# A change to a kernel

A Trainium2 kernel in raw Bass. Each change is traced through the code before it is run; then its result is given, and at the end why.

## The inputs

From the reference program:

~~~python
D_MODEL = 1024
BATCH = 1
SEQ = 512
DEPTH = 1
HEAD_DIM = 64
ATTN_SCALE = HEAD_DIM ** -0.5
SWA_Q_HEADS = 8
SWA_KV_HEADS = 2
SWA_GROUP = SWA_Q_HEADS // SWA_KV_HEADS
SWA_WINDOW = 128
SWA_BLOCK = 128
MOBA_HEADS = 8
MOBA_BLOCK = 256
MOBA_TOPK = 3
MOBA_Q_CHUNK = 32
NUM_BUCKETS = 32
MAX_EXACT = NUM_BUCKETS // 2
MAX_DISTANCE = 2048
N_ATTN_HEADS = SWA_Q_HEADS + MOBA_HEADS
SWA_Q_W = SWA_Q_HEADS * HEAD_DIM
SWA_KV_W = SWA_KV_HEADS * HEAD_DIM
MOBA_W = MOBA_HEADS * HEAD_DIM
N_BRANCHES = 2
IN_WIDTHS = (SWA_Q_W, SWA_KV_W, SWA_KV_W, MOBA_W, MOBA_W, MOBA_W, D_MODEL, D_MODEL)
IN_TOTAL = SWA_Q_W + 2 * SWA_KV_W + 3 * MOBA_W + N_BRANCHES * D_MODEL
D_FF = 4 * D_MODEL
N_MOD = 6
RMS_EPS = 1e-6
DEPTH_2 = 2
CHUNK = 64
N_A = DEPTH_2 // 2
N_B = DEPTH_2 - N_A
CONV_WIDTH = 3
N_HEADS = 16
HEAD_DIM_2 = D_MODEL // N_HEADS
D_FF_2 = -(-8 * D_MODEL // (3 * 256)) * 256
Q_BLOCK = 128
LN_EPS = 1e-5
DEEPNORM_ALPHA = (2.0 * DEPTH_2) ** 0.25
def setup_inputs(seed=0):
    out = dict(first_inputs(seed))
    for name, value in second_inputs(seed + 1).items():
        if name != "x":
            out[name + "_2"] = value
    return out
def setup_inputs(seed=0):
    import zlib
    import numpy as np
    out = dict(_drawn_inputs(seed))
    spreads = {}
    factors = {'norm1_g': 8.0,
     'norm2_g': 3.367,
     'attn_sinks': 64.0,
     'final_g': 2.922,
     'b_ada_2': 4.093,
     'w_ada_kv_2': 2.913,
     'b_ada_kv_2': 8.0,
     'w_k_2': 5.517,
     'w_f_2': 8.0,
     'b_f_2': 8.0,
     'attn_w_q_2': 5.52}
    for name, (base, spread) in spreads.items():
        noise = np.random.default_rng([zlib.crc32(name.encode()), seed]).standard_normal(out[name].shape)
        drawn = base * np.exp(spread * noise) if base else spread * noise
        out[name] = __import__('jax').numpy.asarray(drawn.astype(out[name].dtype))
    for name, factor in factors.items():
        out[name] = (out[name] * factor).astype(out[name].dtype)
    return out
~~~

## The kernel

This version passes the check below. Parts that the changes do not touch are left out, as marked.

~~~python
import math
from contextlib import ExitStack
import numpy as np
import concourse.bass as bass
from concourse import mybir
F = mybir.dt.float32
R = mybir.dt.float32r
ALU = mybir.AluOpType
ACT = mybir.ActivationFunctionType
P = 128
T = 512
D = 1024
KT = D // P
# ... lines 14 to 19 left out
NW = 2
NRAW = 2
# ... lines 22 to 26 left out
_n = 0
# ... lines 28 to 55 left out
class Signal:
    def __init__(self, sem):
        self.sem, self.n, self.at = sem, 0, {}
    def up(self, *event, by=1):
        self.n += by
        return self.also(*event, by=by)
    def also(self, *event, by=1):
        assert self.at.setdefault(event, self.n) == self.n, event
        return by
# ... lines 65 to 67 left out
    def wait_ge(self, signal, *event):
        if self.counting:
            return
        value = signal.at[event]
        if value > self.met.get(signal.sem.name, 0):
            self.met[signal.sem.name] = value
            self.eng.wait_ge(signal.sem, value)
class Counting:
    def step(self, *a, **k):
        return self
# ... lines 78 to 84 stand in the diff
def plan_b(w, c0):
    SLOTS.append(("B", w, 0, c0))
def plan_ffn2(l):
# ... lines 88 to 94 left out
        for hf in range(2):
# ... lines 96 to 123 left out
AT_FOX = len(SLOTS)
for _g in range(4):
    plan_b("w_k_2", 256 * _g)
    plan_b("w_v_2", 256 * _g)
AT_O = len(SLOTS)
# ... lines 129 to 135 stand in the diff
       "swa": ["v0", "v1", "+t0", "v2", "v3", "+t1"]}
LEAD = {"causal": [8, 8, 8, 9, 10, 11, 12, 12], "swa": [10, 11, 12, 12, 12, 13]}
# ... lines 138 to 143 left out
def job_units(job):
    kind, slot = job
# ... lines 146 to 176 left out
        for _ in range(n):
# ... lines 178 to 199 left out
    for n, kind in enumerate(kinds):
# ... lines 201 to 203 left out
        for at, step in enumerate(seq):
# ... lines 205 to 216 left out
    for _ in units:
# ... lines 218 to 230 left out
ADA = []
# ... lines 232 to 244 left out
ADA_SUMS, ADA_LOADS, ADA_REST, ADA_BUF = {}, {}, {}, {}
def stream_ada():
    nxt = ADA_STREAM
    for name, first, hold, end, rate, nbuf in ADA_PARTS:
# ... lines 249 to 266 left out
def build(nc, a, out_t, scratch):
    with ExitStack() as ctx:
        names = [0]
        def sb(stack, shape, dt):
            names[0] += 1
            return stack.enter_context(nc.sbuf_tensor(f"t{names[0]}", [P] + shape, dt))
        banks = ctx.enter_context(nc.psum_tensor("ps", [P, 8 * T], F))
        psum = [banks[:, T * i:T * (i + 1)] for i in range(8)]
        x_t = sb(ctx, [KT, T], F)
        raw = sb(ctx, [NRAW, 2048], F)
        WH = sb(ctx, [NW, 2048], R)
        WL = sb(ctx, [NW, 2048], R)
        H_t = sb(ctx, [2, KT, T], R)
        csb = [sb(ctx, [D], F) for _ in range(2)]
# ... lines 281 to 287 left out
        ada_mem, norm_mem = {}, {}
        def norm_memory(stack):
            m = [sb(stack, [T], F)[:, :] for _ in range(6)]
            return dict(acc=m[0], rs=m[1], sq=m[2:4], tm=m[4:6], s=m[4], dsum=m[5])
# ... lines 292 to 332 left out
        with ExitStack() as ph:
            Q2 = sb(ph, [16, T], R)
            with ExitStack() as inner:
                KVt = sb(inner, [12288], R)
                pt2 = sb(inner, [2, 1280], R)
                QF = [sb(inner, [T], R) for _ in range(2)]
# ... lines 339 to 348 stand in the diff
        def halves(t):
            return t[:, 0, :, :], t[:, 1, :, :]
# ... lines 351 to 357 left out
        X = [x_t[:, k, :] for k in range(KT)]
        HH = halves(H_t)
# ... lines 360 to 362 left out
        blocks = [slice(i * P, (i + 1) * P) for i in range(4)]
# ... lines 364 to 378 left out
        def v_view(b):
            return b[:, 4096:6144].rearrange("p (s t n) -> p s t n", s=2, t=4)
# ... lines 381 to 386 stand in the diff
            return vec[:, VCOL[name] + 8 * l:VCOL[name] + 8 * l + 8]
        def mcol(v, k):
            return mods[:, v * 8 + k:v * 8 + k + 1]
        def slot_view(t, n):
            kt, w = SHAPE[SLOTS[n][0]]
            return t[:, n % NW, :].rearrange("p (kt n) -> p kt n", kt=kt)
        V0, V1 = 6, 12
        def head1(h):
            if h < 8:
                t, g = h // 2, h // 4
                kv = KV1[0]
                return dict(kind="swa", sink=small[:, h:h + 1], q=Qa[:, h, :], qt=("qa", t),
# ... lines 399 to 401 left out
                            r0=64 * (h % 2), s0=64 * g, table=h, width=256)
# ... lines 403 to 438 left out
        def signals(text):
            return [Signal(ctx.enter_context(nc.semaphore(n))) for n in text.split()]
        mm, = signals("matmul_group_done")
        raw_in = signals("raw0_landed raw1_landed")
# ... lines 443 to 446 left out
        cst_in, vec_in, sink_in, bf_in, tab_in, hot_in, wf_in = signals(
            "consts_landed vecs_landed sinks_landed bf_landed table_landed hot_landed wf_landed")
        rows_out, skew_a, skew_b, keep_out, out_done = signals(
            "bias_rows_stored skew0_stored skew1_stored x_kept out_stored")
        keep_in = signals("x_back0 x_back1 x_back2 x_back3")
# ... lines 452 to 457 stand in the diff
        p_lo, p_sum, p_ew, p_x, p_zero, p_fox = signals(
# ... lines 459 to 465 stand in the diff
        def lows_of(name):
            return p_lo if name == "h1" else d_lo
        def slot_lo(on, n):
            on.wait_ge(w_lo_p if n in PIECED else w_lo_d, "slot", n)
# ... lines 470 to 476 left out
        def program_pe(pe, on):
            slot, freed = [0], {}
            def take(kind, w, r0, c0):
                n = slot[0]
                assert SLOTS[n] == (kind, w, r0, c0), (n, SLOTS[n], kind, w, r0, c0)
                slot[0] += 1
                return n
            def claim(b):
                for signal, event in freed.pop(b, ()):
                    on.wait_ge(signal, *event)
            def mm3(o, wh, wl, xh, xl, first, last):
                pe.matmul(o, wh, xh, start=first, stop=False)
                pe.matmul(o, wh, xl, start=False, stop=False)
                return pe.matmul(o, wl, xh, start=False, stop=last)
            def of_h(site):
                return lambda k: (HH[0][:, k, :], HH[1][:, k, :], [(lows_of(site), (site, k))])
            def highs_first(s, n, src, bset, name):
                hi, lo = slot_view(WH, n), slot_view(WL, n)
                for kt in range(4):
                    xh, xl, ready = src(kt)
# ... lines 497 to 507 left out
                ins.then_inc(mm.sem, mm.up("slot", n))
# ... lines 509 to 548 left out
                            ins.then_inc(mm.sem, mm.up("slot", n))
                        else:
                            mm.also("slot", n)
            def norm_shift(site, spare, signal, *event):
                claim(spare)
                on.wait_ge(signal, *event)
                pe.matmul(psum[spare][:, :], ones, X[0], start=True, stop=True).then_inc(mm.sem, mm.up(site, "shift"))
                freed[spare] = [(a_norm, (site, "shift"))]
# ... lines 557 to 577 left out
                    ins.then_inc(mm.sem, mm.up(site, "sums"))
                    claim(7)
                    pe.matmul(d[:, :], ones, m["dsum"], start=True, stop=True).then_inc(mm.sem, mm.up(site, "mean"))
# ... lines 581 to 592 left out
                    ins.then_inc(mm.sem, mm.up(site, "sums"))
# ... lines 594 to 600 left out
                ins.then_inc(mm.sem, mm.up(site, "rs"))
# ... lines 602 to 634 left out
                ins.then_inc(mm.sem, mm.up("turned", st, h, g))
# ... lines 636 to 650 left out
                pe.matmul(o, vl, ph, start=False, stop=j == 3, skip_group_check=True).then_inc(mm.sem, mm.up("sum", st, h, j))
# ... lines 652 to 794 left out
            def ffn2(l, site, AC, h, spare):
                def act_of(n):
                    return lambda k: (AC[n % 2][:, 0, k % 4, :], AC[n % 2][:, 1, k % 4, :], [(d_lo, ("act2", l, n, k % 4))])
                for f in range(5):
# ... lines 799 to 825 left out
                                    ins.then_inc(mm.sem, mm.up("dn", l, 4, i // 4, i % 4))
# ... lines 827 to 830 left out
                    gemm_a(f"gate{l}", 0, 512 * f, 2, of_h(h), 0, ("gt", l, n), lambda i, n=n: [(a_evac, ("gt", l, n, i))],
                           normed=None if f else h, mid=(lambda: norm_shift(site, spare, x_res, "dn", l, 4, 0)) if f == 4 else None)
# ... lines 833 to 850 left out
            for hf in range(2):
                gemm_a("attn_w_q_2", 0, 512 * hf, 2, lambda k: (hq[0][:, k, :], hq[1][:, k, :], [(d_lo, ("hq", k))]), hf,
                       ("q2", hf), lambda i, hf=hf: [(d_lo, ("q2", 4 * hf + i))], first=forget if hf else None,
                       normed=None if hf else "hq")
# ... lines 855 to 864 left out
            for g, banks in ((1, (0, 1)), (2, (2, 4)), (3, (6, 0))):
                n = take("B", "attn_w_o_2", 0, 256 * g)
                for i in range(2):
                    o_tile(n, 2 * g + i, range(8), banks[i])
                    if g == 1 and not i:
# ... lines 870 to 876 stand in the diff
        for g in range(4):
            kv_of[f"fk{g}"] = kv_of[f"fv{g}"] = KV2[g % 2]
        def kv_free(on, name):
            if name in ("k0", "v0"):
                on.wait_ge(mm, "sum", 1, 7, 3)
            elif name in ("fk0", "fv0"):
                on.wait_ge(mm, "end", "q")
            elif name in ("fk1", "fv1"):
                on.wait_ge(mm, "end", "q")
                on.wait_ge(d_fox, "sum rows")
            elif name in ("fk2", "fv2", "fk3", "fv3"):
                on.wait_ge(mm, "sum", 2, 4 * int(name[2]) - 5, 3)
# ... lines 889 to 916 left out
        def weights_turned(st, h, g, bank):
            kind = heads[st][h]["kind"]
            n, b0 = len(group_blocks(kind, g)) * P, TBASE[kind][TGROUPS[kind][g][0]]
            return psum[bank][:, 0:n], pts[st][:, 0, b0:b0 + n], pts[st][:, 1, b0:b0 + n]
        def turned_free(on, st, h, g):
            if h:
                last = {"causal": g, "swa": 2 * g + 1}[heads[st][h - 1]["kind"]]
                if last < 4:
                    on.wait_ge(mm, "sum", st, h - 1, last)
# ... lines 926 to 931 left out
        HALVES = {s: [(f"h{s[1]}", k) for k in range(KT)] for s in ("n1", "n2", "n3", "n4", "n6")}
        HALVES["n5"] = [("hq", k) for k in range(KT)] + [("h5", k) for k in range(KT)]
        HALVES_OF = {"hq": hq}
# ... lines 935 to 940 stand in the diff
        HIDDEN = {c: at for at, c in enumerate(chunks())}
        LAST_POOL = [5, 6, 7]
        LAST_ORDER = [0, 1, 5, 2, 6, 3, 4, 7]
        last_g, last_b = vec8("ln2_g_2", 1), vec8("ln2_b_2", 1)
        def program_act(act, on):
            slot = [0]
            def convert(n):
                on.wait_ge(raw_in[n % NRAW], "landed", n)
                if n >= NW:
                    on.wait_ge(mm, "slot", n - NW)
                act.activation(WH[:, n % NW, :], raw[:, n % NRAW, :], ACT.Copy).then_inc(w_hi.sem, w_hi.up("slot", n))
# ... lines 952 to 956 left out
                act.activation(WH[:, n % NW, s], raw[:, n % NRAW, s], ACT.Copy).then_inc(w_hi.sem, w_hi.up("slot", n, c))
            def take(count):
                for _ in range(count):
                    slot[0] += 1
                    if slot[0] < len(SLOTS) and slot[0] not in PIECED:
                        convert(slot[0])
            def square(site, k, signal, *event):
                m = norm_mem[site]
                if k == 5:
                    act.activation(cols[:, 4:5], rmse, ACT.Sqrt)
                on.wait_ge(signal, *event)
                if k >= 3:
                    on.wait_ge(d_norm, "acc", site, k - 2)
                dst = m["sq"][(k - 1) % 2] if k else m["acc"]
                act.activation(dst, X[k], ACT.Square).then_inc(a_norm.sem, a_norm.up(site, "sq", k))
# ... lines 972 to 981 left out
            def shift(site, spare):
                on.wait_ge(mm, site, "shift")
                act.activation(norm_mem[site]["s"], psum[spare][:, :], ACT.Copy, scale=8.0).then_inc(
                    a_norm.sem, a_norm.up(site, "shift"))
# ... lines 986 to 1024 left out
                    act.activation(sg_b[k], psum[bank][:, :], ACT.Copy).then_inc(a_evac.sem, a_evac.up("gate", k))
# ... lines 1026 to 1160 left out
                        a_norm.sem, a_norm.up("silu", 1))
# ... lines 1162 to 1202 left out
                            a_evac.sem, a_evac.up("gt", l, n, i))
# ... lines 1204 to 1209 left out
                            a_hi.sem, a_hi.up("act2", l, n, i))
# ... lines 1211 to 1277 left out
            for g in (2, 3):
                if g == 3:
                    take(1)
                for k in (2 * g, 2 * g + 1):
                    square("n6", k, x_res, "op", k)
# ... lines 1283 to 1290 stand in the diff
            on.wait_ge(vec_in, "landed")
            for k in LAST_ORDER[:-1]:
                if k in LAST_POOL:
                    on.wait_ge(p_x, "n7", "times", k)
                else:
                    on.wait_ge(d_norm, "n7", "times", k)
                act.activation(X[k], X[k], ACT.Identity, bias=last_b[:, k:k + 1], scale=last_g[:, k:k + 1]).then_inc(
                    a_norm.sem, a_norm.up("n7", "scaled", k))
        def program_dve(dve, on):
            slot = [0]
            def convert(n):
                on.wait_ge(w_hi, "slot", n)
                dve.tensor_tensor(WL[:, n % NW, :], raw[:, n % NRAW, :], WH[:, n % NW, :].bitcast(F), ALU.subtract).then_inc(
                    w_lo_d.sem, w_lo_d.up("slot", n))
# ... lines 1305 to 1315 left out
                ins.then_inc(d_ada.sem, d_ada.up("sum", j))
# ... lines 1317 to 1319 left out
            def take(count, sums=True):
                for _ in range(count):
                    n = slot[0]
                    slot[0] += 1
                    if n + 1 < len(SLOTS) and n + 1 not in PIECED:
                        convert(n + 1)
                    if sums:
                        sums_at(n)
            def silu(which, *parts):
                on.wait_ge(a_norm, "silu", which)
                w = D // len(parts)
                for i, b in enumerate(parts):
                    c = csb[which][:, w * i:w * (i + 1)]
                    ins = dve.tensor_tensor(c, c, b[:, 0:w], ALU.mult)
                ins.then_inc(d_ada.sem, d_ada.up("silu", which))
# ... lines 1335 to 1353 left out
            def residual(k, bank, gate, mod, event, *before):
                on.wait_ge(*before)
                on.wait_ge(d_cols, "mod", mod)
                on.wait_ge(mm, *event)
                return dve.scalar_tensor_tensor(out=X[k], in0=psum[bank][:, :], scalar=gate, in1=X[k], op0=ALU.mult,
                                                op1=ALU.add)
            def sum7(site, *event):
                d = norm_mem[site]["dsum"]
                on.wait_ge(x_res, *event)
                on.wait_ge(p_sum, "dsum", site, 6)
                dve.tensor_tensor(d, d, X[7], ALU.add).then_inc(d_norm.sem, d_norm.up("dsum", site))
            def add(site, k):
                m = norm_mem[site]
                on.wait_ge(a_norm, site, "sq", k)
                if k > 1:
                    on.wait_ge(d_norm, "acc", site, k - 1)
                dve.tensor_tensor(m["acc"], m["acc"], m["sq"][(k - 1) % 2], ALU.add).then_inc(
                    d_norm.sem, d_norm.up("acc", site, k))
            def shift(site, *before):
                on.wait_ge(a_norm, site, "shift")
                for k in range(KT):
                    on.wait_ge(*before[k])
                    dve.tensor_tensor(X[k], X[k], norm_mem[site]["s"], ALU.subtract).then_inc(
                        d_norm.sem, d_norm.up(site, "shifted", k))
# ... lines 1378 to 1413 left out
                        d_norm.sem, d_norm.up(site, "times", k))
# ... lines 1415 to 1420 left out
            def low_half(lo, src, hi, *event):
                on.wait_ge(a_hi, *event)
                dve.tensor_tensor(lo, src, hi.bitcast(F), ALU.subtract).then_inc(d_lo.sem, d_lo.up(*event))
# ... lines 1424 to 1467 left out
                    dve.tensor_tensor(sm, sm, es, ALU.add).then_inc(d_soft.sem, d_soft.up("total", st, h))
# ... lines 1469 to 1508 left out
            ins.then_inc(d_ada.sem, d_ada.up("silu", 0))
# ... lines 1510 to 1682 left out
                            d_evac.sem, d_evac.up("up", l, n, i))
# ... lines 1684 to 1692 left out
                        x_res.sem, x_res.up("dn", l, n, k))
# ... lines 1694 to 1759 left out
            dve.tensor_tensor_scan(fr, z2, z1, 0.0, ALU.mult, ALU.add).then_inc(d_fox.sem, d_fox.up("sums"))
            on.wait_ge(a_gate, "fhi")
            dve.tensor_tensor(z3, fr, fhi[0:32, :].bitcast(F), ALU.subtract).then_inc(d_fox.sem, d_fox.up("lo"))
# ... lines 1763 to 1782 left out
                         *((d_norm, "n6", "shifted", k) if k else (keep_in[0], "landed"))).then_inc(x_res.sem, x_res.up("op", k))
# ... lines 1784 to 1795 left out
                project(k, bank)
            sum7("n6", "op", 7)
            add("n6", 7)
# ... lines 1799 to 1805 stand in the diff
            on.wait_ge(mm, "n7", "mean")
            on.wait_ge(x_res, "dn", 1, 5, 7)
            for k in (0, 1, 2, 5):
                centre(k)
            on.wait_ge(a_norm, "n7", "rs")
            for k, ahead in ((0, 6), (1, 7), (2, 3), (3, 4), (4, None)):
                on.wait_ge(d_norm, "n7", "centred", k)
                dve.tensor_tensor(X[k], X[k], psum[5][:, :], ALU.mult).then_inc(d_norm.sem, d_norm.up("n7", "times", k))
                if ahead:
                    centre(ahead)
        def program_pool(pool, on):
# ... lines 1817 to 1822 left out
                    w_lo_p.sem, w_lo_p.up("slot", n, c))
                if c == 3:
                    w_lo_p.also("slot", n)
            def take(count):
                for _ in range(count):
                    n = slot[0]
                    slot[0] += 1
                    if AT_BRANCH <= n < AT_MLP:
                        for j in ADA_LOADS.get(n, ()):
                            ada_load(j)
# ... lines 1833 to 1839 left out
                    signal.sem, signal.up("landed", j, by=16))
            def total(site, k, signal, *event):
                d = norm_mem[site]["dsum"]
                on.wait_ge(signal, *event)
                if k:
                    on.wait_ge(p_sum, "dsum", site, k - 1)
                    pool.tensor_tensor(d, d, X[k], ALU.add).then_inc(p_sum.sem, p_sum.up("dsum", site, k))
                else:
                    pool.tensor_copy(d, X[k]).then_inc(p_sum.sem, p_sum.up("dsum", site, k))
# ... lines 1849 to 1931 left out
                wf_in.sem, wf_in.up("landed", by=16))
# ... lines 1933 to 1965 left out
            def ffn2(l, site):
                take(33)
                for k in range(7):
                    total(site, k, x_res, "dn", l, 5, k)
# ... lines 1970 to 1989 left out
                pool.tensor_tensor(z3, z3, z2, ALU.mult).then_inc(p_fox.sem, p_fox.up("times", n))
# ... lines 1991 to 1993 left out
            pool.tensor_tensor(z3, z3, e1, ALU.mult).then_inc(p_fox.sem, p_fox.up("gate"))
# ... lines 1995 to 1998 left out
            on.wait_ge(p_fox, "one")
            for r, one, gates in gate_places(KV2[0]):
                ins = pool.memset(one.bitcast(F), 1.0)
            ins.then_inc(p_fox.sem, p_fox.up("ones of BF"))
# ... lines 2003 to 2006 left out
            total("n6", 0, d_norm, "n6", "shifted", 0)
            for k in range(1, 7):
                total("n6", k, x_res, "op", k)
            for k in range(KT):
# ... lines 2011 to 2017 stand in the diff
                pool.tensor_tensor(X[k], X[k], norm_mem["n7"]["rs"], ALU.mult).then_inc(p_x.sem, p_x.up("n7", "times", k))
            k = LAST_POOL[-1]
            on.wait_ge(vec_in, "landed")
            on.wait_ge(p_x, "n7", "times", k)
            pool.tensor_scalar(X[k], X[k], last_g[:, k:k + 1], last_b[:, k:k + 1], ALU.mult, ALU.add).then_inc(
                p_x.sem, p_x.up("n7", "scaled", k))
        def program_sp(sp, on):
            slot = [0]
            def load(n):
                kind, w, r0, c0 = SLOTS[n]
                kt, nn = SHAPE[kind]
# ... lines 2029 to 2034 stand in the diff
            def ada_load(j):
                name, row = ADA[j][0], ADA[j][1]
                signal = ada_landed(j)
                part, i = ADA_BUF[j]
                before = [b for b in range(j) if ADA_BUF[b] == (part, i)]
                if before:
                    on.wait_ge(d_ada, "sum", before[-1])
                elif j == 7:
                    on.wait_ge(d_ada, "silu", 0)
                sp.dma_start(ada_buffer(j).rearrange("p (a k) -> p a k", a=2),
                             a[name][row:row + 256, :].rearrange("(a p) k -> p a k", p=P)).then_inc(
                    signal.sem, signal.up("landed", j, by=16))
# ... lines 2047 to 2061 left out
                    x_in[hf].sem, x_in[hf].up("landed", by=16))
# ... lines 2063 to 2085 left out
                    x_in[2 + hf].sem, x_in[2 + hf].up("landed", by=16))
# ... lines 2087 to 2102 left out
                    keep_in[j].sem, keep_in[j].up("landed", by=16))
# ... lines 2104 to 2173 left out
~~~

## The check

Each version is built for the chip and then run in the instruction-level simulator with its race detector on. The run must end, and the outputs must be finite and agree with the reference within bounds. A version can fail by a data race, a semaphore race, a deadlock, NaN or inf, wrong values, a read of memory that it has not written, or a refusal by the build. The simulator fills memory that was never written with NaN and refuses most reads of bytes that still belong to an earlier tile.

## Change 1, to the kernel above

~~~diff
--- before.py
+++ after.py
@@ -78,7 +78,7 @@
     matmul = transpose = activation = tensor_tensor = tensor_scalar = tensor_copy = step
     scalar_tensor_tensor = tensor_tensor_reduce = tensor_tensor_scan = reciprocal = memset = step
     dma_start = then_inc = step
-SHAPE = {"A": (4, 512), "B": (8, 256), "C": (2, 1024)}
+SHAPE = {"A": (4, 512), "B": (8, 256), "C": (2, 1024), "S": (8, 256)}
 SLOTS = []
 def plan_a(w, r0, c0, n):
     SLOTS.extend(("A", w, r0 + 512 * s, c0) for s in range(n))
@@ -129,7 +129,35 @@
 for _g in range(4):
     plan_b("attn_w_o_2", 256 * _g)
 AT_LAST = len(SLOTS)
-plan_ffn2(1)
+ROLE = {}
+def plan_role(kind, w, r0, c0, *role):
+    ROLE[len(SLOTS)] = role
+    SLOTS.append((kind, w, r0, c0))
+def plan_last():
+    for f in range(4):
+        for w, what in (("gate1", "gate"), ("up1", "up")):
+            for p in range(2):
+                if f:
+                    plan_role("S", w, 0, 512 * f + 256 * p, what, f, p)
+                else:
+                    plan_role("A", w, 512 * p, 0, what, f, p)
+        for hf in range(2):
+            plan_role("A", "down1", 512 * f, 512 * hf, "down", f, hf)
+    plan_role("S", "gate1", 0, 2560, "gate", 4, 0)
+    plan_role("S", "up1", 0, 2560, "up", 4, 0)
+    plan_role("S", "gate1", 0, 2048, "gate", 5, 0)
+    plan_role("C", "down1", 2560, 0, "down4", 4, 0)
+    plan_role("S", "gate1", 0, 2304, "gate", 5, 1)
+    for p in range(2):
+        plan_role("S", "up1", 0, 2048 + 256 * p, "up", 5, p)
+    for hf in range(2):
+        plan_role("A", "down1", 2048, 512 * hf, "down", 5, hf)
+plan_last()
+def in_products(n):
+    return n in ROLE and SLOTS[n][0] == "S"
+BEFORE = {}
+for _n in sorted(n for n in ROLE if in_products(n)):
+    BEFORE[_n] = max((m for m in BEFORE), default=None)
 PIECED = {0, 1} | set(range(4, 12)) | set(range(AT_FOX + 3, AT_O + 2)) | {
     s + 1 for s in (AT_MLP, AT_CONV, AT_FFN, AT_Q, AT_LAST)}
 SEQ = {"causal": ["v0", "t2", "v1", "t3", "+t0", "v2", "+t1", "v3"],
@@ -339,10 +367,21 @@
             with ExitStack() as top:
                 norm_mem["n6"] = norm_memory(top)
         with ExitStack() as ph:
-            norm_mem["n7"] = norm_memory(ph)
-            AC7 = [sb(ph, [2, 4, T], R) for _ in range(2)]
-            g7_b = [sb(ph, [T], F)[:, :] for _ in range(4)]
-            f7_b = [sb(ph, [T], F)[:, :] for _ in range(4)]
+            with ExitStack() as inner:
+                h6_all = sb(inner, [KT, T], F)
+            AC7 = sb(ph, [2, 4, T], R)
+            with ExitStack() as inner:
+                m = [sb(inner, [T], F)[:, :] for _ in range(5)]
+            TT = sb(ph, [2, 4, 4, 256], R)
+            with ExitStack() as inner:
+                T_f = sb(inner, [4, 4, 256], F)
+            SS = sb(ph, [2, 4, 512], R)
+            g7_b = sb(ph, [2, 1024], F)
+            u7_b = sb(ph, [2, 1024], F)
+            p1_b = sb(ph, [256], F)
+            u34_b = sb(ph, [512], F)
+            m.append(sb(ph, [T], F)[:, :])
+            norm_mem["n7"] = dict(acc=m[0], rs=m[1], sq=m[2:4], dsum=m[4], s=m[5])
         def ada_buffer(j):
             part, i = ADA_BUF[j]
             return ada_mem[part][i]
@@ -381,6 +420,31 @@
         def forget_cols(t):
             return t.rearrange("p (k a n) -> p k a n", k=KT, a=2)
         gate_cols = wfr[:, :].rearrange("p (k a n) -> p k a n", k=KT, a=1).broadcast_to([P, KT, 2, 16])
+        H6 = [h6_all[:, k, :] for k in range(KT)]
+        def quarters(rows):
+            return rows[:, 0:4, 0:256], rows[:, 4:8, 0:256], rows[:, 0:4, 256:512], rows[:, 4:8, 256:512]
+        def raw_block(t, n, kq, m):
+            return t[:, n % NW, :].rearrange("p (kt n) -> p kt n", kt=8)[:, 4 * kq:4 * kq + 4, P * m:P * m + P]
+        def raw_part(t, n, part):
+            v = t[:, n % NW, :].rearrange("p (kt n) -> p kt n", kt=8)
+            return v[:, 4:8, P:2 * P] if part else v[:, :, 0:P]
+        def sum_f(i):
+            return csb[i // 2][:, 512 * (i % 2):512 * (i % 2) + 512]
+        def sum_pair(s, pair):
+            return SS[:, s, 2 * pair:2 * pair + 2, :].rearrange("p a n -> p (a n)")
+        def region(b, i):
+            return banks[:, 4 * b * T + 256 * i:4 * b * T + 256 * i + 256]
+        def two_regions(b, i, j):
+            v = banks[:, 4 * b * T:4 * b * T + 4 * T].rearrange("p (r n) -> p r n", n=256)
+            return v[:, i:j + 1:j - i, :]
+        def doubled(t):
+            return t.rearrange("p (a n) -> p a n", a=1).broadcast_to([P, 2, 256])
+        def bank_set(n):
+            what, f, p = ROLE[n]
+            return int(what == "up") if f == 4 else p
+        def joined(n):
+            what, f, p = ROLE[n]
+            return (g7_b if what == "gate" else u7_b)[:, p, :]
         def mod8(v):
             return mods[:, 8 * v:8 * v + 8]
         def vec8(name, l=0):
@@ -452,6 +516,8 @@
         mask_in, = signals("mask_landed")
         bias_in = signals("bias0_landed bias1_landed")
         w_hi, w_lo_d, w_lo_p = signals("weight_hi weight_lo_by_dve weight_lo_by_pool")
+        p_sums, a_sums, d_sums, d_join, d_turn, a_turn = signals(
+            "pool_weight_sums act_sums_hi dve_sums_lo dve_products_joined dve_input_sums act_input_sums_hi")
         a_evac, a_hi, a_norm, a_exp, a_gate = signals("act_evacuated act_hi_half act_norm_step act_probabilities act_forget")
         d_cols, d_ada, d_lo, d_evac, x_res, d_norm, d_soft, d_fox = signals(
             "dve_columns dve_ada_sum dve_lo_half dve_evacuated residual_added dve_norm_step dve_softmax_step dve_forget")
@@ -459,7 +525,7 @@
             "pool_lo_half pool_norm_sum pool_elementwise pool_x_scaled pool_zeroed pool_forget")
         every = [mm, *raw_in, *ada_in["sp"], *ada_in["pool"], *ada_first, *c_in, *x_in, cst_in, vec_in, sink_in, bf_in, tab_in, hot_in,
                  wf_in, rows_out, skew_a, skew_b, keep_out, *keep_in, out_done, mask_in, *bias_in, w_hi, w_lo_d, w_lo_p, a_evac, a_hi, a_norm,
-                 a_exp, a_gate, d_cols, d_ada, d_lo, d_evac, x_res, d_norm, d_soft, d_fox, p_lo, p_sum, p_ew, p_x, p_zero, p_fox]
+                 a_exp, a_gate, d_cols, d_ada, d_lo, d_evac, x_res, d_norm, d_soft, d_fox, p_lo, p_sum, p_ew, p_x, p_zero, p_fox, p_sums, a_sums, d_sums, d_join, d_turn, a_turn]
         def ada_landed(j):
             part, i = ADA_BUF[j]
             return ada_first[i] if part == "start" else ada_in["pool" if part == "branch" else "sp"][i]
@@ -870,7 +936,87 @@
                         norm_shift("n6", 3, x_res, "op", 0)
             norm_finish("n6", True, d_norm, "times")
             at_end("pe", 7, mm)
-            ffn2(1, "n7", AC7, "h6", 7)
+            def seven_products(w, c0, before_last=None):
+                n = take("S", w, 0, c0)
+                b = bank_set(n)
+                hi, lo = slot_view(WH, n), slot_view(WL, n)
+                tops = [(HH[0][:, k, 0:256], HH[1][:, k, 0:256]) for k in range(KT)]
+                ends_ = [(HH[0][:, k, 256:512], HH[1][:, k, 256:512]) for k in range(KT)]
+                turned = [[(TT[:, 0, i, k, :], TT[:, 1, i, k, :]) for k in range(4)] for i in range(4)]
+                plain = [[(hi[:, k, blocks[m]], lo[:, k, blocks[m]]) for k in range(KT)] for m in range(2)]
+                sums = [[(SS[:, 0, i, blocks[k]], SS[:, 1, i, blocks[k]]) for k in range(4)] for i in range(4)]
+                def product(at, weights, inputs, name):
+                    o = region(b, at)
+                    for k in range(4):
+                        (wh, wl), (xh, xl) = weights[k], inputs[k]
+                        ins = mm3(o, wh, wl, xh, xl, k == 0, k == 3)
+                    ins.then_inc(mm.sem, mm.up("product", n, name))
+                on.wait_ge(w_lo_d, "raw", n, 0)
+                claim(4 * b)
+                product(0, plain[0][0:4], tops[0:4], 1)
+                product(1, plain[0][4:8], tops[4:8], 2)
+                on.wait_ge(w_lo_d, "raw", n, 1)
+                on.wait_ge(d_turn, "lo", 3)
+                claim(4 * b + 1)
+                product(3, plain[1][4:8], turned[3], 4)
+                mm.also("raw used", n)
+                on.wait_ge(d_sums, "pair", n, 0)
+                claim(4 * b + 2)
+                product(5, sums[0], turned[0], 5)
+                product(2, sums[1], turned[1], 6)
+                if before_last:
+                    before_last()
+                on.wait_ge(d_sums, "pair", n, 1)
+                product(4, sums[2], turned[2], 7)
+                claim(4 * b + 3)
+                product(6, sums[3], ends_[4:8], 3)
+                mm.also("slot", n)
+                freed[4 * b] = [(d_join, ("first", n))]
+                freed[4 * b + 1] = freed[4 * b + 2] = [(d_join, ("third", n))]
+                freed[4 * b + 3] = [(d_join, ("fourth", n))]
+            def hidden(k):
+                return AC7[:, 0, k % 4, :], AC7[:, 1, k % 4, :]
+            def ffn_last():
+                def down(f, orders):
+                    for hf in range(2):
+                        gemm_a("down1", 512 * f if f < 4 else 2048, 512 * hf, 1,
+                               lambda k: (*hidden(k), [(d_lo, ("act2", 1, f, k % 4))]), hf, ("dn", 1, f, hf),
+                               lambda i, hf=hf: [(x_res, ("dn", 1, f, 4 * hf + i))], orders[hf])
+                    mm.also("used", "act2", 1, f)
+                gemm_a("gate1", 0, 0, 2, of_h("h6"), 0, ("gt", 1, 0), lambda i: [(a_evac, ("gt", 1, 0, i))], normed="h6")
+                gemm_a("up1", 0, 0, 2, of_h("h6"), 1, ("up", 1, 0), lambda i: [(d_evac, ("up", 1, 0, i))])
+                down(0, "ki")
+                for f in range(1, 4):
+                    for w in ("gate1", "up1"):
+                        for p in range(2):
+                            seven_products(w, 512 * f + 256 * p)
+                    down(f, "ki")
+                seven_products("gate1", 2560)
+                seven_products("up1", 2560)
+                seven_products("gate1", 2048)
+                n = take("C", "down1", 2560, 0)
+                slot_lo(on, n)
+                hi, lo = slot_view(WH, n), slot_view(WL, n)
+                for hf in range(2):
+                    for kt in range(2):
+                        on.wait_ge(d_lo, "act2", 1, 4, kt)
+                        for i in range(4):
+                            bank = 4 * (1 - hf) + i
+                            if kt == 0:
+                                claim(bank)
+                            c = slice(512 * hf + i * P, 512 * hf + (i + 1) * P)
+                            ins = mm3(psum[bank][:, :], hi[:, kt, c], lo[:, kt, c], *hidden(kt), kt == 0, kt == 1)
+                            if kt == 1:
+                                ins.then_inc(mm.sem, mm.up("dn", 1, 4, hf, i))
+                                freed[bank] = [(x_res, ("dn", 1, 4, 4 * hf + i))]
+                mm.also("slot", n)
+                mm.also("used", "act2", 1, 4)
+                norm_shift("n7", 7, x_res, "dn", 1, 4, 0)
+                seven_products("gate1", 2304)
+                for p in range(2):
+                    seven_products("up1", 2048 + 256 * p)
+                down(5, "ki")
+            ffn_last()
             norm_finish("n7", True, d_norm, "times")
             at_end("pe", 8, mm)
         kv_of = {"k1": KV1[1], "v1": KV1[1], "k0": KV1[0], "v0": KV1[0]}
@@ -935,6 +1081,8 @@
         H_FREE = {"h2": "end of h1", "h3": "end of h2", "h4": "end of h3", "h5": "end of h4"}
         def norm_buffers(site):
             m = norm_mem[site]
+            if site == "n6":
+                return H6
             return list(m["sq"]) + ([] if site in ("n1", "n2") else [m["acc"]])
         def chunks():
             return [(n, i) for n in range(6) for i in range(2 if n == 4 else 4)]
@@ -1283,8 +1431,79 @@
             root("n6", True, lne)
             normed("n6", "h6", cA, cB, ("fold", "h6"))
             at_end("act", 7, a_hi)
+            def ffn_last():
+                def raw_hi(n, part):
+                    on.wait_ge(raw_in[n % NRAW], "landed", n)
+                    on.wait_ge(mm, "raw used" if in_products(n - NW) else "slot", n - NW)
+                    act.activation(raw_part(WH, n, part), raw_part(raw, n, part), ACT.Copy).then_inc(
+                        w_hi.sem, w_hi.up("raw", n, part))
+                def sums_hi(n, pair):
+                    on.wait_ge(p_sums, "pair", n, pair)
+                    if BEFORE[n] is None:
+                        on.wait_ge(d_turn, "lo", 3)
+                    else:
+                        on.wait_ge(mm, "product", BEFORE[n], (6, 3)[pair])
+                    act.activation(sum_pair(0, pair), csb[pair][:, :], ACT.Copy).then_inc(
+                        a_sums.sem, a_sums.up("pair", n, pair))
+                def silu(n):
+                    on.wait_ge(d_join, "fourth", n)
+                    act.activation(joined(n), joined(n), ACT.Silu).then_inc(a_evac.sem, a_evac.up("silu", n))
+                used = [None]
+                def hidden_hi(n):
+                    f, p = ROLE[n][1:]
+                    on.wait_ge(d_evac, "times", n)
+                    on.wait_ge(mm, "used", "act2", 1, f - 1)
+                    act.activation(AC7[:, 0, 2 * p:2 * p + 2, :].rearrange("p a n -> p (a n)"), joined(n), ACT.Copy).then_inc(
+                        a_hi.sem, a_hi.up("act2", 1, f, p))
+                for n in range(AT_LAST, len(SLOTS)):
+                    what, f, part = ROLE[n]
+                    behind = n - 1 if in_products(n - 1) else None
+                    after = n + 1 < len(SLOTS)
+                    if in_products(n):
+                        sums_hi(n, 1)
+                    elif behind and ROLE[behind][0] == "up":
+                        hidden_hi(behind)
+                    if after and in_products(n + 1):
+                        raw_hi(n + 1, 0)
+                    if behind:
+                        if ROLE[behind][0] == "gate":
+                            silu(behind)
+                        elif in_products(n):
+                            hidden_hi(behind)
+                    slot[0] += 1
+                    if after and in_products(n + 1):
+                        raw_hi(n + 1, 1)
+                    elif after and n + 1 not in PIECED:
+                        convert(n + 1)
+                    if in_products(n):
+                        on.wait_ge(mm, "product", n, 2)
+                        if BEFORE[n] is not None:
+                            on.wait_ge(d_join, "first", BEFORE[n])
+                        act.activation(p1_b[:, :], region(bank_set(n), 0), ACT.Copy).then_inc(
+                            a_evac.sem, a_evac.up("first product", n))
+                    if (what, f, part) == ("gate", 5, 1):
+                        shift("n7", 7)
+                    if after and in_products(n + 1):
+                        sums_hi(n + 1, 0)
+                    if (what, f, part) == ("gate", 0, 1):
+                        for i in range(4):
+                            on.wait_ge(mm, "gt", 1, 0, i)
+                            act.activation(g7_b[:, i // 2, T * (i % 2):T * (i % 2) + T], psum[i][:, :], ACT.Silu).then_inc(
+                                a_evac.sem, a_evac.up("gt", 1, 0, i))
+                        for i in (0, 2, 1, 3):
+                            on.wait_ge(d_turn, "sum", i)
+                            act.activation(TT[:, 0, i, :, :], T_f[:, i, :, :], ACT.Copy).then_inc(
+                                a_turn.sem, a_turn.up("hi", i))
+                    if (what, f, part) == ("up", 0, 1):
+                        for i in range(4):
+                            on.wait_ge(d_evac, "up", 1, 0, i)
+                            act.activation(AC7[:, 0, i, :], u7_b[:, i // 2, T * (i % 2):T * (i % 2) + T], ACT.Copy).then_inc(
+                                a_hi.sem, a_hi.up("act2", 1, 0, i))
+                    if (what, f) == ("down", 5):
+                        for k in range(4 * part, 4 * part + 4):
+                            square("n7", k, x_res, "dn", 1, 5, k)
             stage_end(on, 7, "pe", "dve", "pool")
-            ffn2(1, "n7", AC7, 7, g7_b, f7_b)
+            ffn_last()
             root("n7", True, lne)
             on.wait_ge(mm, "n7", "rs")
             act.activation(norm_mem["n7"]["rs"], psum[5][:, :], ACT.Copy).then_inc(a_norm.sem, a_norm.up("n7", "rs"))
@@ -1799,7 +2018,138 @@
             roots("n6", True)
             normed("n6", "h6", True, x_before=lambda k: (x_res, "op", k) if k else (d_norm, "n6", "shifted", 0))
             at_end("dve", 7, d_lo)
-            ffn2(1, "n7", AC7, f7_b, 96, "n6", lambda: None)
+            def ffn_last():
+                site = "n7"
+                def raw_lo(n, part):
+                    on.wait_ge(w_hi, "raw", n, part)
+                    dve.tensor_tensor(raw_part(WL, n, part), raw_part(raw, n, part), raw_part(WH, n, part).bitcast(F),
+                                      ALU.subtract).then_inc(w_lo_d.sem, w_lo_d.up("raw", n, part))
+                    if part:
+                        w_lo_d.also("slot", n)
+                def sums_lo(n, pair):
+                    on.wait_ge(a_sums, "pair", n, pair)
+                    dve.tensor_tensor(sum_pair(1, pair), csb[pair][:, :], sum_pair(0, pair).bitcast(F), ALU.subtract).then_inc(
+                        d_sums.sem, d_sums.up("pair", n, pair))
+                def first(n):
+                    on.wait_ge(a_evac, "first product", n)
+                    on.wait_ge(mm, "product", n, 6)
+                    f, p = ROLE[n][1:]
+                    if ROLE[n][0] == "up" and f > 1:
+                        on.wait_ge(a_hi, "act2", 1, *((f - 1, p) if (f, p) != (5, 1) else (3, 1)))
+                    elif ROLE[n][0] == "up":
+                        on.wait_ge(a_hi, "act2", 1, 0, 2 * p + 1)
+                    dve.tensor_tensor(joined(n)[:, 0:512].rearrange("p (a n) -> p a n", a=2), doubled(p1_b[:, :]),
+                                      two_regions(bank_set(n), 1, 2), ALU.add).then_inc(d_join.sem, d_join.up("first", n))
+                def second(n):
+                    on.wait_ge(mm, "product", n, 7)
+                    on.wait_ge(d_join, "first", n)
+                    dve.tensor_tensor(u34_b[:, :].rearrange("p (a n) -> p a n", a=2), doubled(joined(n)[:, 256:512]),
+                                      two_regions(bank_set(n), 4, 5), ALU.add).then_inc(d_join.sem, d_join.up("second", n))
+                def third(n):
+                    on.wait_ge(d_join, "second", n)
+                    dve.tensor_tensor(joined(n)[:, 512:1024].rearrange("p (a n) -> p a n", a=2), doubled(u34_b[:, 0:256]),
+                                      two_regions(bank_set(n), 3, 5), ALU.add).then_inc(d_join.sem, d_join.up("third", n))
+                def fourth(n):
+                    on.wait_ge(mm, "product", n, 3)
+                    dve.tensor_tensor(joined(n)[:, 256:512], u34_b[:, 256:512], region(bank_set(n), 6), ALU.add).then_inc(
+                        d_join.sem, d_join.up("fourth", n))
+                def times_gate(n):
+                    f, p = ROLE[n][1:]
+                    on.wait_ge(d_join, "fourth", n)
+                    on.wait_ge(a_evac, "silu", n - (1 if f == 4 else 2 if f < 4 or p else 3))
+                    dve.tensor_tensor(joined(n), joined(n), g7_b[:, p, :], ALU.mult).then_inc(
+                        d_evac.sem, d_evac.up("times", n))
+                def hidden_lo(n):
+                    f, p = ROLE[n][1:]
+                    on.wait_ge(a_hi, "act2", 1, f, p)
+                    dve.tensor_tensor(AC7[:, 1, 2 * p:2 * p + 2, :].rearrange("p a n -> p (a n)"), joined(n),
+                                      AC7[:, 0, 2 * p:2 * p + 2, :].rearrange("p a n -> p (a n)").bitcast(F),
+                                      ALU.subtract).then_inc(d_lo.sem, d_lo.up("act2", 1, f, 2 * p))
+                    d_lo.also("act2", 1, f, 2 * p + 1)
+                def input_sums():
+                    b11, b21, b12, b22 = quarters(h6_all)
+                    for i, x, y, done in ((0, b12, b11, None), (2, b22, b12, None), (1, b22, T_f[:, 0, :, :], 0),
+                                          (3, b21, T_f[:, 1, :, :], 1)):
+                        if done is not None:
+                            on.wait_ge(d_turn, "sum", done)
+                        dve.tensor_tensor(T_f[:, i, :, :], x, y, ALU.subtract).then_inc(d_turn.sem, d_turn.up("sum", i))
+                def down(f, k, bank):
+                    if f == 0:
+                        last = (p_x, "n6", k)
+                    elif f == 5:
+                        last = (d_norm, site, "shifted", k)
+                    else:
+                        last = (x_res, "dn", 1, f - 1, k)
+                    residual(k, bank, mcol(V1 + 5, k), 96, ("dn", 1, f, k // 4, k % 4), *last).then_inc(
+                        x_res.sem, x_res.up("dn", 1, f, k))
+                def shifts(*ks):
+                    on.wait_ge(a_norm, site, "shift")
+                    for k in ks:
+                        on.wait_ge(x_res, "dn", 1, 4, k)
+                        dve.tensor_tensor(X[k], X[k], norm_mem[site]["s"], ALU.subtract).then_inc(
+                            d_norm.sem, d_norm.up(site, "shifted", k))
+                for n in range(AT_LAST, len(SLOTS)):
+                    what, f, part = ROLE[n]
+                    behind = n - 1 if in_products(n - 1) else None
+                    raised = behind and ROLE[behind][0] == "up"
+                    after = n + 1 < len(SLOTS)
+                    if behind:
+                        fourth(behind)
+                    if raised:
+                        times_gate(behind)
+                    if in_products(n):
+                        sums_lo(n, 1)
+                    elif raised:
+                        hidden_lo(behind)
+                    if after and in_products(n + 1):
+                        raw_lo(n + 1, 0)
+                    if raised and in_products(n):
+                        hidden_lo(behind)
+                    slot[0] += 1
+                    if after and in_products(n + 1):
+                        raw_lo(n + 1, 1)
+                    elif after and n + 1 not in PIECED:
+                        convert(n + 1)
+                    if (what, f, part) == ("gate", 5, 1):
+                        shifts(0, 1, 2, 3)
+                    if (what, f, part) == ("up", 5, 0):
+                        shifts(4, 5, 6, 7)
+                    if (what, f, part) == ("gate", 0, 1):
+                        input_sums()
+                    if (what, f, part) == ("up", 0, 0):
+                        for i in (0, 2, 1, 3):
+                            on.wait_ge(a_turn, "hi", i)
+                            dve.tensor_tensor(TT[:, 1, i, :, :], T_f[:, i, :, :], TT[:, 0, i, :, :].bitcast(F),
+                                              ALU.subtract).then_inc(d_turn.sem, d_turn.up("lo", i))
+                    if in_products(n):
+                        first(n)
+                    if after and in_products(n + 1):
+                        sums_lo(n + 1, 0)
+                    if in_products(n):
+                        second(n)
+                        third(n)
+                    if (what, f, part) == ("up", 0, 1):
+                        for i in range(4):
+                            b = u7_b[:, i // 2, T * (i % 2):T * (i % 2) + T]
+                            on.wait_ge(a_evac, "gt", 1, 0, i)
+                            on.wait_ge(mm, "up", 1, 0, i)
+                            dve.tensor_tensor(b, psum[4 + i][:, :], g7_b[:, i // 2, T * (i % 2):T * (i % 2) + T],
+                                              ALU.mult).then_inc(d_evac.sem, d_evac.up("up", 1, 0, i))
+                            low_half(AC7[:, 1, i, :], b, AC7[:, 0, i, :], "act2", 1, 0, i)
+                    if what == "down4":
+                        for k in range(KT):
+                            down(4, k, 4 * (1 - k // 4) + k % 4)
+                    if what == "down":
+                        for k in range(4 * part, 4 * part + 4):
+                            if f == 5 and k == 7:
+                                add(site, 6)
+                            down(f, k, k)
+                            if f == 5 and 2 <= k < 7:
+                                add(site, k - 1)
+                sum7(site, "dn", 1, 5, 7)
+                add(site, 7)
+                roots(site, True)
+            ffn_last()
             def centre(k):
                 dve.tensor_tensor(X[k], X[k], psum[7][:, :], ALU.subtract).then_inc(
                     d_norm.sem, d_norm.up("n7", "centred", k))
@@ -2011,7 +2361,28 @@
                 next_piece(k)
                 rescale("n6", "h6", k, cC, cD)
             at_end("pool", 7, p_x)
-            ffn2(1, "n7")
+            def weight_sums(n):
+                a21, a22, a11, a12 = (raw_block(raw, n, kq, m) for kq, m in ((0, 1), (1, 1), (0, 0), (1, 0)))
+                s = [sum_f(i).rearrange("p (k n) -> p k n", k=4) for i in range(4)]
+                on.wait_ge(raw_in[n % NRAW], "landed", n)
+                if BEFORE[n] is None:
+                    on.wait_ge(d_ada, "sum", len(ADA) - 1)
+                else:
+                    on.wait_ge(d_sums, "pair", BEFORE[n], 0)
+                pool.tensor_tensor(s[0], a21, a22, ALU.add).then_inc(p_sums.sem, p_sums.up("sum", n, 0))
+                on.wait_ge(p_sums, "sum", n, 0)
+                pool.tensor_tensor(s[1], s[0], a11, ALU.subtract).then_inc(p_sums.sem, p_sums.up("pair", n, 0))
+                if BEFORE[n] is not None:
+                    on.wait_ge(d_sums, "pair", BEFORE[n], 1)
+                pool.tensor_tensor(s[2], a11, a21, ALU.subtract).then_inc(p_sums.sem, p_sums.up("sum", n, 2))
+                on.wait_ge(p_sums, "pair", n, 0)
+                pool.tensor_tensor(s[3], a12, s[1], ALU.subtract).then_inc(p_sums.sem, p_sums.up("pair", n, 1))
+            slot[0] = len(SLOTS)
+            for n in range(AT_LAST, len(SLOTS)):
+                if in_products(n):
+                    weight_sums(n)
+            for k in range(7):
+                total("n7", k, x_res, "dn", 1, 5, k)
             on.wait_ge(a_norm, "n7", "rs")
             for k in LAST_POOL:
                 on.wait_ge(d_norm, "n7", "centred", k)
@@ -2029,6 +2400,8 @@
                 signal = raw_in[n % NRAW]
                 if n >= NRAW:
                     on.wait_ge(w_lo_p if n - NRAW in PIECED else w_lo_d, "slot", n - NRAW)
+                    if in_products(n - NRAW):
+                        on.wait_ge(p_sums, "pair", n - NRAW, 1)
                 sp.dma_start(raw[:, n % NRAW, :].rearrange("p (kt n) -> p kt n", kt=kt),
                              a[w][r0:r0 + kt * P, c0:c0 + nn].rearrange("(kt p) n -> p kt n", p=P)).then_inc(
                     signal.sem, signal.up("landed", n, by=16))
~~~

### Trace

1. Diff in order.
- `SHAPE["S"]=(8,256)`; `plan_last`, `ROLE` and `BEFORE` replace `plan_ffn2(1)`.
- SBUF: `h6_all`, `AC7`, `TT`, `T_f`, `SS`, `g7_b`, `u7_b`, `p1_b`, `u34_b`, new `norm_mem["n7"]`. View helpers for raw blocks, sums and PSUM regions.
- Six semaphores, also put in `every`.
- PE: `seven_products`, `ffn_last`. `norm_buffers("n6")` returns `H6`.
- ACT and DVE: own `ffn_last`. Pool: `weight_sums`. SP: an extra wait on `p_sums`.

2. Slots. f=0 takes 6, f=1..3 take 18, and the tail takes 9, so 33, equal to the old pool `take(33)`. PE takes gate 2560, up 2560, gate 2048, C, gate 2304, up 2048, up 2304, down, down: the planned order. Width 2816 = 2560+256 is covered.

3. Algebra. Pool: S1=a21+a22, S2=S1-a11, S3=a11-a21, S4=a12-S2. DVE: T1=b12-b11, T2=b22-T1, T3=b22-b12, T4=b21-T2. Products: 1=a11·b11 (region 0), 2=a12·b21 (1), 4=a22·T4 (3), 5=S1·T1 (5), 6=S2·T2 (2), 7=S3·T3 (4), 3=S4·b22 (6). `first` gives C11=M1+M2 and U2=M1+M6; `second` gives U3=U2+M7 and U4=U2+M5; `third` gives C21=U3+M4 and C22=U3+M5; `fourth` gives C12=U4+M3. T4 has its sign flipped, which matches the plus. `joined` is [m0: C11|C12, m1: C21|C22], the layout copied to `AC7[2p:2p+2]`. The arithmetic is right.

4. PSUM. Do two groups in one bank spoil each other? Each product finishes its four k before the next starts, and the Trainium skill's PSUM page says `first_mm` clears bits, not data. Region 0 therefore survives product 2. ACT reads region 0 after `"product", n, 2`, the last write to bank 4b. DVE `first` waits for that ACT copy and product 6; product 4 had already written region 3, so banks 4b and 4b+1 are quiet. `second` waits for product 7, the last write to bank 4b+2. `fourth` waits for product 3. Frees: 4b on first, 4b+1 and 4b+2 on third (after second), 4b+3 on fourth. Every reader is covered. Each DVE add has one PSUM input.

5. Bank sets in the tail. gate4 uses set 0, up4 set 1, gate5/0 set 0. C hf=0 uses banks 4–7 and hf=1 uses 0–3; DVE reads `4*(1-k//4)+k%4`, the same. `norm_shift` claims 7 through `x_res dn 1 4 3`; gate5/1 claims 7 at product 3 through `a_norm shift`. ACT runs that shift in the gate5/1 iteration after waiting only for product 2 and the shift matmul. No cycle.

6. Weight slots. `raw_hi(n)` overwrites `WH[n%2]` after "raw used" n-2, placed after product 4; products 5, 6, 7, 3 read `SS`, not `WH`. Parts 0 and 1 cover a11, a12, a22; a21 is never read plain. After S slots `convert` waits "slot" n-2, which exists by `mm.also`. For up5/0 the slot n-2 is C, and the conditional selects "slot". SP reload waits the DVE low half (after ACT) and pool's `pair 1`, whose increment follows its last raw read.

7. `csb`. Pool's s[0], s[1] wait for `d_sums pair BEFORE 0`, and s[2], s[3] for pair 1; DVE signals after ACT's read. In-pool RAWs wait on "sum" 0 and "pair" 0. The first write waits for the last `d_ada sum`; older `csb` readers are in lines left out.

8. `SS`: hi pair 0 waits product 6 of BEFORE, after the readers 5 and 6; pair 1 waits product 3. The low half follows through `a_sums`. BEFORE of gate5/1 is gate5/0, skipping C.

9. Aliases. From the base: `h6_all` 0–16 KiB under `AC7`; n7 m[0:5] at 16–26 under `TT` 16–48; `T_f` 48–64 exactly under `SS`. Is `h6_all` dead when `AC7` is written? ACT writes it after `d_evac up 1 0 i`, and DVE issued `input_sums` two slots earlier. Is `T_f` dead before `SS`? The first `sums_hi` waits `d_turn lo 3`, last in order 0,2,1,3. `TT` low covers the old n6 memory at 32–44: DVE waits `a_turn`, and ACT had passed `stage_end(on, 7, "pe", "dve", "pool")`. n7 `acc`, `sq` and `dsum` are written after `x_res dn 1 5 k`, hence after every `TT` matmul. `T_f` itself has no fresh wait on DVE, but old `KVt` there was read by attention matmuls that precede the n6 projections DVE waited for. Total about 85 KiB, below the 94 KiB of the attention phase.

10. `h6_all` before its reads: `norm_buffers("n6")` gives eight buffers, and the users' indexing is left out. The low halves, made on DVE before `at_end("dve", 7, d_lo)`, precede `input_sums`. Likewise `norm_mem["n7"]` lacks `tm`; the visible n7 users take acc, rs, sq, dsum and s only. Whether a hidden user wants `tm` is not printed.

11. `joined` reuse. `times_gate` waits silu n-1 for f=4, n-2 for f<4 and up5/1, n-3 for up5/0; positions x, x+1(C), x+2, x+3, x+4 give x and x+2, right. `first` on up waits the ACT read: (f-1,p), except (5,1) waits (3,1), since f=4 has only p=0. f=1 waits (0,2p+1). `p1_b` waits `first` of BEFORE. `u34_b` is rewritten after `fourth` on the same engine, and `second` waits for `d_join` `"first"` of its own slot, which comes after that `fourth`.
`AC7` high waits "used" f-1; the low half follows ACT.

12. Cycles, at middle slot n. ACT: sums_hi(n,1) needs product n-1,3; DVE signalled its `d_sums` one iteration earlier. ACT then does raw_hi(n+1), silu(n-1), the product copy, sums_hi(n+1,0). DVE: fourth(n-1), sums_lo(n,1), raw_lo(n+1), first(n), sums_lo(n+1,0), second, third. PE product 7 needs sums_lo(n,1), issued before first(n). Pool pair 1 of n needs d_sums(n-1,1), an earlier DVE iteration. Each wait points backward. In the first S slot, pool needs raw landed n, loaded after DVE's convert of n-2. No loop closes.

13. Norm tail: square(3) needs acc 1, issued after down(5,2). square(7) needs acc 5, issued after down(5,6). add(6) precedes down(5,7) and needs sq 6, which needs acc 4. sum7 needs pool's dsum 6. All can be met.

14. Weighing. Seven products add some rounding, but every sum is split into high and low halves, so the error should stay near fp32. The riskiest new access is `SS` over `T_f`, closed by `on.wait_ge(d_turn, "lo", 3)`. What remains open is hidden: `tm`, the H6 indexing, older `csb` readers. No printed line shows a fault, so the forecast is a pass.

Verdict before the run: it passes the check (chance of passing: 79 in 100).

### Result

The version passed the check. It also gave the right result on a Trainium2 chip.

## Why change 1 passed

A near version failed with a data race:

~~~text
PsumBankConflict: PSUM bank conflict (core 0): Activation READ(ps) and the earlier PE WRITE(ps) both use PSUM bank 0, partitions 0-31, and nothing orders them: the earlier instruction is PE instruction #7533 and engine Activation is only synchronized with PE instructions through #7521.
Prior Instruction I-9003 :  PE Matmult out=[dt.float32@ps_set+256:[[4096, 128], [1, 256]]] in=[dt.float32r@t5_set+3584:[[8192, 128], [1, 256]], dt.float32r@t4_set+1792:[[4096, 128], [1, 128]]] start_tensor_calc=False stop_tensor_calc=True tile_size=(128, 128) tile_position=(0, 0)  update:S[matmul_group_done]++1
[cut]
~~~

From that version to this one:

~~~diff
--- before.py
+++ after.py
@@ -1477,5 +1477,5 @@
                         convert(n + 1)
                     if in_products(n):
-                        on.wait_ge(mm, "product", n, 1)
+                        on.wait_ge(mm, "product", n, 2)
                         if BEFORE[n] is not None:
                             on.wait_ge(d_join, "first", BEFORE[n])
~~~

The easiest place to break is the ACT copy of product 1. `region(b, i)` is 256 fp32 wide, so regions 0 and 1 are the two halves of one 512-wide bank. PE issues `product(0, ...)` and then `product(1, ...)` with nothing between them. ACT reads region 0 with `act.activation(p1_b[:, :], region(bank_set(n), 0), ACT.Copy)`, and the line that keeps it right is `on.wait_ge(mm, "product", n, 2)`.

The near version waited for product 1. Its data was complete, but PE could still be writing `ps_set+256`, which is region 1 of bank 0. The message shows this: ACT is synchronized only through #7521 and the conflicting write is #7533. The distance of 12 is the four k steps of product 2 times three matmuls in `mm3`, and the write has `stop_tensor_calc=True`, so it is the last matmul of that product.

The rule comes from the message and from the Trainium skill's PSUM page: two engines must be ordered by bank and quadrant, not by address. That page says such a collision on trn2 raises an error and can corrupt the read. The near version on a chip: not run.

After product 2 the bank is not rewritten until `freed[4 * b] = [(d_join, ("first", n))]` is met. DVE's `first` itself waits for ACT's `"first product"`.

The trace in hindsight. The forecast was right. Step 4 decided it: it asked about whole banks, named product 2 as "the last write to bank 4b", and followed every free to its last reader.

One statement is false. Step 5 says ACT reaches the shift "after waiting only for product 2 and the shift matmul"; the same iteration also waits for `p_sums`, for product 3 of `BEFORE[n]` and for `d_join` `"first"` of `BEFORE[n]`.

Step 9 supports the reuse of `h6_all` by issue order; the firmer line is ACT's own `on.wait_ge(d_turn, "sum", i)` for all four sums.

The `tm`, `H6` indexing and older `csb` reader doubts rested on left-out lines. The pass settles them for the simulator, and the correct chip result shows no harm in that run.

To carry over. When matmul outputs are packed several to a PSUM bank, check that another engine's read waits for the last PE write to that bank, not just the write that made its data, and that the next PE write there waits for the read.
